# A change to a kernel

A Trainium2 kernel in raw Bass. Each change is traced through the code before it is run; then its result is given, and at the end why.

## The inputs

From the reference program:

~~~python
D_MODEL = 1024
BATCH = 1
SEQ = 128
DEPTH = 1
DEC_BATCH = 1
DEC_SEQ = 512
PAST_LEN = 128
GRID_W = 64
HEAD_DIM = 64
N_Q_HEADS = 8
N_KV_HEADS = 2
GQA_GROUP = N_Q_HEADS // N_KV_HEADS
D_ATTN = N_Q_HEADS * HEAD_DIM
D_KV = N_KV_HEADS * HEAD_DIM
RWKV_HEAD = 64
N_RWKV_HEADS = 8
D_RWKV = N_RWKV_HEADS * RWKV_HEAD
DECAY_LORA = 32
AAA_LORA = 32
GATE_LORA = 96
D_RWKV_IN = 3 * D_RWKV + 2 * DECAY_LORA + 2 * AAA_LORA + GATE_LORA
D_IN = D_ATTN + 2 * D_KV + D_RWKV_IN
D_MIX = D_ATTN + D_RWKV
RWKV_SPLITS = [D_RWKV, 2 * D_RWKV, 3 * D_RWKV, 3 * D_RWKV + 2 * DECAY_LORA, 3 * D_RWKV + 2 * DECAY_LORA + 2 * AAA_LORA]
N_GROUPS = 4
EXPERTS_PER_GROUP = 4
N_EXPERTS = N_GROUPS * EXPERTS_PER_GROUP
TOP_K_FINE = 2
D_EXPERT = 512
Q_BLOCK = 128
ROPE_THETA = 10000.0
NORM_EPS = 1e-6
GN_EPS = 64e-5
DECAY_SCALE = 0.6065306597
kernel_name = 'hymba_gqa_rwkv7_hmoe_diffusion_step'
~~~

The reference program's inputs, by name, type and shape:

~~~text
x_prompt: float32 [1, 128, 1024]
x_sample: float32 [1, 512, 1024]
cache_k: float32 [1, 1, 128, 2, 64]
cache_v: float32 [1, 1, 128, 2, 64]
state_rwkv: float32 [1, 1, 2, 8, 64, 64]
c: float32 [1, 1024]
c_ctx: float32 [1024]
w_mod: float32 [1, 1024, 6144]
b_mod: float32 [1, 6144]
norm1_g: float32 [1, 1024]
norm2_g: float32 [1, 1024]
w_in: float32 [1, 1024, 2528]
mu_shift: float32 [1, 2, 1760]
q_norm_g: float32 [1, 64]
k_norm_g: float32 [1, 64]
w0: float32 [1, 2, 512]
w_lora_up: float32 [1, 2, 32, 512]
a0: float32 [1, 2, 512]
a_lora_up: float32 [1, 2, 32, 512]
g_lora_up: float32 [1, 96, 512]
k_k: float32 [1, 512]
k_a: float32 [1, 512]
r_k: float32 [1, 8, 64]
ln_x_g: float32 [1, 512]
ln_x_b: float32 [1, 512]
w_out: float32 [1, 1024, 1024]
router_c: float32 [1, 1024, 4]
router_c_b: float32 [1, 4]
router_f: float32 [1, 1024, 16]
router_f_b: float32 [1, 16]
exp_gate: float32 [1, 16, 1024, 512]
exp_up: float32 [1, 16, 1024, 512]
exp_down: float32 [1, 16, 512, 1024]
~~~

## The kernel

This version passes the check below. Parts that the changes do not touch are left out, as marked.

~~~python
from contextlib import ExitStack
import numpy as np
import concourse.bass as bass
from concourse import mybir
F32 = mybir.dt.float32
I32 = mybir.dt.int32
ACT = mybir.ActivationFunctionType
ALU = mybir.AluOpType
AX = mybir.AxisListType
P = 128
D = 1024
KT = D // P
T_CTX, T_LAT = 128, 512
T = T_CTX + T_LAT
NTT = T // P
# ... lines 16 to 21 left out
D_RWKV = 512
# ... lines 23 to 26 left out
C = 64
NCH = T // C
DS = 0.6065306597
# ... lines 30 to 41 stand in the diff
BIG = 3.0e38
_CONST = {}
def _const_cols():
    at = 0
    for name, n in (("ident", P), ("sel", 2 * P), ("istack", C), ("upto", 2 * P), ("blockones", P),
# ... lines 47 to 60 stand in the diff
    q = np.arange(P)
    half, pos = q // C, q % C
    put("ident", np.eye(P))
# ... lines 64 to 92 left out
    for g in range(4):
        sel[32 * g, 0] = 1
        sel[32 * g + 1, 1] = 1
# ... lines 96 to 108 stand in the diff
        self.eng, self.sem, self.n = eng, sem, 0
    def __call__(self, ins):
        self.n += 1
        ins.then_inc(self.sem, 1)
        self.eng.wait_ge(self.sem, self.n)
def build(nc, x_prompt, x_sample, cache_k, cache_v, state_rwkv, c, c_ctx, w_mod, b_mod, norm1_g, norm2_g, w_in,
# ... lines 115 to 117 left out
    ctx = ExitStack()
    with ctx:
        phase_sems = []
        def sem(name):
            one = nc.alloc_semaphore(name)
            phase_sems.append(one)
            return one
        top = [0]
        arena = ctx.enter_context(nc.sbuf_tensor("arena", [P, 53000], F32))
        ps = ctx.enter_context(nc.psum_tensor("ps", [P, 8, 512], F32))
        def view(at, *shape):
            n = int(np.prod(shape))
            assert at + n <= 53000, (at, n)
            v = arena[:, at:at + n]
            if len(shape) == 1:
                return v
            names = "abcdef"[:len(shape)]
            return v.rearrange("p (%s) -> p %s" % (" ".join(names), " ".join(names)), **dict(zip(names, shape)))
# ... lines 136 to 139 left out
        const = take(NCONST)
        def cst(name, *shape):
            a, n = _CONST[name]
            v = const[:, a:a + n]
            if len(shape) < 2:
                return v
            names = "abcdef"[:len(shape)]
            return v.rearrange("p (%s) -> p %s" % (" ".join(names), " ".join(names)), **dict(zip(names, shape)))
# ... lines 148 to 158 left out
        LORA_AT = top[0]
# ... lines 160 to 165 left out
        pc_all = take(2, NC4, NCH)
        wsel = take(2, NTT)
        slot_f = take(2, NTT)
# ... lines 169 to 175 stand in the diff
        CB = top[0]
        rws = view(CB, NET, T)
        qk = view(CB + NET * T, NTT, D_ATTN + D_KV)
        vv = view(CB + NET * T + NTT * (D_ATTN + D_KV), NTT, D_KV)
        R = CB + NET * T + NTT * D_QKV
# ... lines 181 to 187 stand in the diff
        shift1 = view(at, 2, D); gain1 = view(at + 2 * D, 2, D); at += 4 * D
        ring = view(at, 3, KT, 512); at += 3 * KT * 512
        hT = view(at, KT, T); at += KT * T
# ... lines 191 to 208 left out
        def chunk_of(what):
            kind, j = what
# ... lines 211 to 219 left out
        ld_const, ld_const2, ld_small, ld_ring0, ld_ring1, ld_ring2 = (
            sem(n) for n in ("ld_const", "ld_const2", "ld_small", "ld_ring0", "ld_ring1", "ld_ring2"))
# ... lines 222 to 248 left out
        sq = qn
# ... lines 250 to 274 left out
        with nc.Block() as block:
            @block.sync
            def _(sp):
                for n, (what, slot) in enumerate(order1):
                    src, w = chunk_of(what)
                    if held_by[what]:
                        kind, j = held_by[what]
                        if kind == "mod":
                            sp.wait_ge(modrow_mm, j + 1)
                        elif kind == "qkv":
                            sp.wait_ge(qkv_mm, 2 * NTT)
                        elif kind == "rw":
                            sp.wait_ge(rw_mm, 2 + 4 * ((j + 1) % 4))
                        else:
                            sp.wait_ge(mod2_mm, j + 1)
                    sp.dma_start(ring[:, slot, :, 0:w], src).then_inc(ld_ring[slot], 16)
                    for tt in TOKENS_AFTER.get(n, ()):
# ... lines 292 to 298 stand in the diff
                sp.dma_start(new_cache_v[0, 0].rearrange("s h d -> s (h d)"), vv[:, 0, :]).then_inc(st_cv, 16)
                sp.dma_start(new_cache_k[0, 0].rearrange("s h d -> s (h d)"), qn[:, 0, 512:640]).then_inc(kc_out, 16)
                sp.wait_ge(st_cv, 16)
                sp.wait_ge(kc_out, 16)
            @block.gpsimd
            def _(pool):
# ... lines 305 to 308 left out
                for dst, src in small:
                    pool.dma_start(dst, src, allow_slow_non_contiguous=True).then_inc(ld_small, 16)
                pool.wait_ge(lora_zero, 1)
                for z in range(2):
                    pool.dma_start(lora_w[32 * z:32 * z + 32, z, :], w_lora_up[0, z]).then_inc(ld_small, 16)
                    pool.dma_start(lora_w[64:65, z, :], w0[0, z].unsqueeze(0)).then_inc(ld_small, 16)
# ... lines 315 to 330 left out
            def _(act):
                for i, v in enumerate((c_ctx, c[0])):
                    act.dma_start(cond[:, 0, i, :], v.rearrange("(p k) -> p k", k=KT)).then_inc(ld_cond, 16)
                act.dma_start(const[:, 0:EARLY_CONST], consts[:, 0:EARLY_CONST]).then_inc(ld_const, 16)
# ... lines 335 to 420 left out
            def _(dve):
# ... lines 422 to 426 left out
                def biased(j):
                    dve.wait_ge(mod_cp, j + 1)
                    row = modrow[0:2, j % 2, :]
# ... lines 430 to 439 left out
                def scaled(tt):
                    cc = 0 if tt == 0 else 1
# ... lines 442 to 448 left out
                def shifted(tt):
                    cc = 0 if tt == 0 else 1
# ... lines 451 to 512 left out
                for n, e in enumerate(E_ORDER):
# ... lines 514 to 531 left out
                    for J in ROW_AT.get(n, ()):
# ... lines 533 to 536 left out
                        row = mrow2[0:2, J % 2, :]
# ... lines 538 to 656 left out
        at = CHM + 8 * NC4 * T
# ... lines 658 to 663 left out
        zrow = view(53000 - D, D)
# ... lines 665 to 671 left out
        z_set, z_done = sem("zrow_set"), sem("zero_done")
# ... lines 673 to 703 left out
        STEPS = NCH
# ... lines 705 to 746 left out
        with nc.Block() as block:
            @block.sync
# ... lines 749 to 760 stand in the diff
                    pool.wait_ge(st_row[u], 16 * NMOD2 // 2)
                pool.memset(zrow, 0.0).then_inc(z_set, 1)
            @block.tensor
# ... lines 764 to 908 left out
            def _(act):
# ... lines 910 to 920 left out
                def key_factors(c4):
                    act.wait_ge(siga_ok, 2 * c4 + 2)
                    for z in range(2):
                        act.activation(part(z, K_, c4), part(z, B_, c4), ACT.Identity, bias=ka1v[:, c4:c4 + 1],
                                       scale=kav[:, c4:c4 + 1]).then_inc(kf_ok, 1)
# ... lines 926 to 1091 left out
            def _(pool):
                nc.clear_and_free_semaphores(phase_sems)
# ... lines 1094 to 1173 left out
        with nc.Block() as block:
            @block.sync
            def _(sp):
# ... lines 1177 to 1181 left out
                for s in range(2, STEPS):
# ... lines 1183 to 1186 left out
                    for k, done in enumerate((d1_mm, l5_mm, d2_mm)):
# ... lines 1188 to 1196 left out
                        else:
                            a4 = k if s in (6, 8) else 3
                            to, src, got = (bonus2, bonus_d, ld_bo) if s < 8 else (attnX, attn_d, ld_at)
# ... lines 1200 to 1207 left out
            def _(pool):
                for s in range(STEPS):
                    if s >= 2:
                        pool.wait_ge(y_mm, s - 1)
                    u = UV[s % 2]
                    for z in range(2):
                        for p in range(2):
                            pool.dma_start(rows(u, 1 - z)[:, z, p * NC4:(p + 1) * NC4], rows(vt, p)[:, chunk_at(z, s)]).then_inc(ld_v[s % 2], 16)
                    for z in range(2):
                        if s or z:
                            pool.wait_ge(u_zero, 2 * s + z)
                        pool.memset(rows(u, z)[:, z], 0.0).then_inc(u_zero, 1)
                    if s == 0:
                        pool.wait_ge(u_zero, 2)
                        pool.memset(states[0], 0.0).then_inc(zeroed, 1)
            @block.tensor
            def _(pe):
# ... lines 1225 to 1235 left out
                def inner(s):
# ... lines 1237 to 1240 left out
                    for p in range(2):
                        for j in range(NC4):
                            h = p * NC4 + j
                            for z in range(2):
                                X = (T1 if z == 0 else T2)[g % 2]
# ... lines 1246 to 1357 left out
                for s in range(STEPS):
                    more = s + 1 < STEPS
# ... lines 1360 to 1399 left out
            def _(act):
# ... lines 1401 to 1416 left out
                for s in range(STEPS):
                    more = s + 1 < STEPS
# ... lines 1419 to 1441 left out
            def _(dve):
# ... lines 1443 to 1483 left out
                for s in range(STEPS):
                    more = s + 1 < STEPS
# ... lines 1486 to 1529 left out
        XS = 53000 - NTT * D
        xs2 = view(XS, NTT, D)
        gate2 = view(XS - 2 * D, 2, D)
# ... lines 1533 to 1537 left out
        wg = [view(RING + j * PIECE, KT, FE) for j in (1, 7, 5)]
        wu = [view(RING + j * PIECE, KT, FE) for j in (2, 3, 6)]
        wd = [view(RING + j * PIECE, 4, D) for j in (8, 4, 0)]
# ... lines 1541 to 1547 stand in the diff
            return exp_up[0][bass.ds(e, 1)].squeeze(0).rearrange("(p k) n -> p k n", p=P)
        def down_of(e):
            return exp_down[0][bass.ds(e, 1)].squeeze(0).rearrange("(p k) n -> p k n", p=P)
# ... lines 1551 to 1557 stand in the diff
        for n in range(NE):
            at, to = sum(CAPQ[:n]), sum(CAPQ[:n + 1])
            FIRST_ROUND.append(at // 4)
            LAST_ROUND.append((to - 1) // 4)
            for r in range(at // 4, (to - 1) // 4 + 1):
                lo, hi = max(at, 4 * r), min(to, 4 * r + 4)
                SEGS[r].append((n, lo - 4 * r, lo - at, hi - lo))
# ... lines 1565 to 1571 stand in the diff
        def rows_landed(r):
            return 16 * sum(len(SEGS[i]) for i in range(r % 2, r + 1, 2))
        lv = [LORA_AT]
        def small_view(*shape):
            v = view(lv[0], *shape)
            lv[0] += int(np.prod(shape))
            assert lv[0] <= LORA_AT + 4 * D_RWKV
            return v
# ... lines 1580 to 1584 left out
        route_w, shift_w = view(COND_AT, 2, KT, NG + NE), view(lv[0], 2, KT, NG + NE)
        E12, prod2 = small_view(2, NTT, NE), small_view(2, NTT, NE)
        mod_cols, base, ssq_half = small_view(2, 2, KT), small_view(2, NG + NE), small_view(2)
# ... lines 1588 to 1597 stand in the diff
             "ld_x5", "ld_mods2", "ld_gate2", "bl_ok", "gm_ok", "gsq_ok", "gv_ok",
             "gs_ok", "yn_ok", "yT_mm", "g_mm", "cat_ok", "mix_mm", "x2_ok",
# ... lines 1600 to 1607 left out
        with nc.Block() as block:
            @block.sync
            def _(sp):
                load_wout(sp, 1)
                for tt in range(NTT):
                    src_x = x_prompt[0] if tt == 0 else x_sample[0, (tt - 1) * P:tt * P, :]
                    sp.dma_start(xs2[:, tt, :], src_x).then_inc(ld_x5, 16)
                for a, i in enumerate((2, 1)):
                    for cc in range(2):
                        sp.dma_start(mod_cols[:, a, cc, :], mod_d[cc, D * i:D * (i + 1)].rearrange("(k p) -> p k", p=P),
                                     allow_slow_non_contiguous=True).then_inc(ld_cols, 16)
                for i, dst, done in ((2, gain2, ld_m2), (1, shift2, ld_m2), (3, gate2, ld_g2b)):
                    for cc in range(2):
                        sp.dma_start(dst[:, cc, :], mod_d[cc, D * i:D * (i + 1)].partition_broadcast(P)).then_inc(done, 16)
                sp.dma_start(wu[0], exp_up[0, FIXED[0]].rearrange("(p k) n -> p k n", p=P)).then_inc(ld_u[0], 16)
# ... lines 1623 to 1633 stand in the diff
                for b, (t0, t1) in enumerate(BATCHES):
                    pool.wait_ge(slot_ok, b + 1)
                    for tt in range(t0, t1):
                        for r in range(2):
                            pool.indirect_dma_start(
                                out=xg_d, out_offset=bass.IndirectOffsetOnAxis(ap=slot_i[:, r * NTT + tt:r * NTT + tt + 1], axis=0),
                                in_=h2[tt], in_offset=None).then_inc(scattered[b], 16)
            @block.scalar
            def _(act):
# ... lines 1643 to 1660 left out
                def x2_turned(tt):
                    act.wait_ge(h2T_mm, 2 * tt + 1)
                    act.activation(h2T_of(tt, 0), ps[:, 6, :].rearrange("p (k t) -> p k t", t=P), ACT.Copy).then_inc(h2T_ok, 1)
                    if tt < NTT - 1:
                        act.wait_ge(h2T_mm, 2 * tt + 2)
                        act.activation(h2T_of(tt, 1), ps[:, 7, :].rearrange("p (k t) -> p k t", t=P), ACT.Copy).then_inc(h2T_ok, 1)
# ... lines 1667 to 1673 left out
                def half_squares(tt, half):
# ... lines 1675 to 1678 left out
                    cols = slice(512 * half, 512 * half + 512)
# ... lines 1680 to 1702 left out
            def _(pe):
# ... lines 1704 to 1749 left out
                def route_logits(tt):
                    cc = 0 if tt == 0 else 1
# ... lines 1752 to 1807 left out
            def _(dve):
# ... lines 1809 to 1855 left out
                def residual(tt, halves=(0, 1)):
                    cc = 0 if tt == 0 else 1
# ... lines 1858 to 1861 left out
                    for half in halves:
                        cols = slice(512 * half, 512 * half + 512)
# ... lines 1864 to 1880 left out
                def normed(tt):
                    cc = 0 if tt == 0 else 1
# ... lines 1883 to 1953 left out
                ch(dve.tensor_copy(offs[:, 0], cst("expert_row")))
# ... lines 1955 to 1972 left out
                ch(dve.tensor_tensor(cnt, offs[:, NTT], cst("expert_row"), ALU.subtract))
                ch(dve.scalar_tensor_tensor(key, cnt, 16.0, cst("tie"), ALU.mult, ALU.add))
                ch(dve.tensor_tensor(sq, key.unsqueeze(1).to_broadcast([P, NE, NE]), key.unsqueeze(2).to_broadcast([P, NE, NE]), ALU.is_gt))
                ch(dve.tensor_reduce(rank, sq, AX.X, ALU.add))
                ch(dve.tensor_tensor(sq, rank.unsqueeze(1).to_broadcast([P, NE, NE]),
# ... lines 1978 to 1994 stand in the diff
            if len(SEGS[r]) == 1:
# ... lines 1996 to 2001 stand in the diff
            @block.sync
            def _(sp):
# ... lines 2004 to 2008 left out
                for _, n, k in order:
                    r = LAST_ROUND[n - 3]
                    e = expert_at(sp, n)
                    if k == 0:
                        sp.wait_ge(g6_mm, r + 1)
                        sp.dma_start(wg[n % 3], gate_of(e)).then_inc(ld_g[n % 3], 16)
                    elif k == 1:
# ... lines 2016 to 2022 stand in the diff
                with sp.If(more > 0):
# ... lines 2024 to 2030 stand in the diff
                            sp.wait_ge(o_gm, j + 1)
                            sp.dma_start(wg[OSLOT], gate_of(e)).then_inc(o_gate, 16)
                            sp.wait_ge(o_um, j + 1)
                            sp.dma_start(wu[OSLOT], up_of(e)).then_inc(o_up, 16)
                            sp.wait_ge(o_ym, j + 1)
                            sp.dma_start(wd[OSLOT], down_of(e)).then_inc(o_down, 16)
            @block.tensor
            def _(pe):
                def x_turn(r):
                    pe.wait_ge(ld_xg[r % 2], rows_landed(r))
                    for k in range(KT):
                        mm = pe.transpose(ps[:, XT0 + k // 4, (k % 4) * P:(k % 4 + 1) * P], xg[r % 2][:, k::KT], ident)
                    mm.then_inc(xgT_mm, 1)
                def gate_up(r):
                    pe.wait_ge(xgT_ok, r + 1)
# ... lines 2046 to 2053 left out
                def h_turn(r):
                    pe.wait_ge(hid_ok, r + 1)
                    for k in range(4):
                        mm = pe.transpose(ps[:, HT, k * P:(k + 1) * P], hid[:, k::4], ident)
                    mm.then_inc(hT6_mm, 1)
                def down(r):
                    for n, _, q0, _ in SEGS[r]:
                        if q0 == 0:
# ... lines 2062 to 2075 stand in the diff
                h_turn(0)
                for r in range(1, NR):
                    gate_up(r)
# ... lines 2079 to 2082 left out
                down(NR - 1)
                pe.wait_ge(over_ok, 1)
                more = n_over(pe)
# ... lines 2086 to 2096 stand in the diff
                            pe.wait_ge(o_xo, j + 1)
                            pe.wait_ge(o_gate, j * 16 + 16)
                            for k in range(KT):
                                mm = pe.matmul(ps[:, GA, :], xgT[:, k, :], wg[OSLOT][:, k, :], start=(k == 0), stop=(k == KT - 1))
                            mm.then_inc(o_gm, 1)
                            pe.wait_ge(o_up, j * 16 + 16)
                            for k in range(KT):
                                mm = pe.matmul(ps[:, UP, :], xgT[:, k, :], wu[OSLOT][:, k, :], start=(k == 0), stop=(k == KT - 1))
                            mm.then_inc(o_um, 1)
                            pe.wait_ge(o_hid, j + 1)
                            for k in range(4):
                                mm = pe.transpose(ps[:, HT, k * P:(k + 1) * P], hid[:, k::4], ident)
                            mm.then_inc(o_ht, 1)
                            pe.wait_ge(o_ho, j + 1)
                            pe.wait_ge(o_down, j * 16 + 16)
# ... lines 2112 to 2115 left out
                            mm.then_inc(o_ym, 1)
            @block.scalar
            def _(act):
                def sigmoid(r):
                    act.wait_ge(g6_mm, r + 1)
                    act.activation(sg, ps[:, GA, :], ACT.Sigmoid).then_inc(sg_ok, 1)
                def x_out(r):
                    act.wait_ge(xgT_mm, r + 1)
                    act.activation(xgT, ps[:, XT0:XT0 + 2, :].rearrange("p b (k t) -> p (b k) t", t=P), ACT.Copy).then_inc(xgT_ok, 1)
# ... lines 2125 to 2172 stand in the diff
            def _(dve):
                ch = Chain(dve, dve6)
                def wide(v, n):
# ... lines 2176 to 2193 stand in the diff
                        ch(dve.scalar_tensor_tensor(ntile, over, float(P * j), ntile, ALU.is_gt, ALU.add))
                    ch(dve.tensor_tensor_scan(incl, one16, ntile, 0.0, ALU.mult, ALU.add))
                    ch(dve.tensor_tensor(ovpos, incl, ntile, ALU.subtract))
# ... lines 2197 to 2199 left out
                def overflow_rows(hot):
                    iota = cst("tile_iota")
# ... lines 2202 to 2205 left out
                    ch(dve.tensor_reduce(over_f[:, 1:1 + NOV], late, AX.X, ALU.add))
                    ch(dve.scalar_tensor_tensor(ovsum, ovpos, -float(P), capE, ALU.mult, ALU.add))
                    ch(dve.tensor_tensor(ovsum, ovsum, cst("expert_row"), ALU.add))
# ... lines 2209 to 2231 stand in the diff
                    ch(dve.tensor_scalar(m1f[:, ts], e2[:, ts], 1.0, None, ALU.add))
# ... lines 2233 to 2238 stand in the diff
                    dve.wait_ge(hsg_ok, r + 1)
# ... lines 2240 to 2305 stand in the diff
        'exp_gate', 'exp_up', 'exp_down']
_OUTS = [((1, T_CTX, D), 'float32'), ((1, T_LAT, D), 'float32'), ((1, 1, T_CTX, NKV, HD), 'float32'),
         ((1, 1, T_CTX, NKV, HD), 'float32'), ((1, 1, 2, 8, HD, HD), 'float32')]
# ... lines 2309 to 2325 left out
~~~

## The check

Each version is built for the chip and then run in the instruction-level simulator with its race detector on. The run must end, and the outputs must be finite and agree with the reference within bounds. A version can fail by a data race, a semaphore race, a deadlock, NaN or inf, wrong values, a read of memory that it has not written, or a refusal by the build. The simulator fills memory that was never written with NaN and refuses most reads of bytes that still belong to an earlier tile.

## Change 1, to the kernel above

~~~diff
--- before.py
+++ after.py
@@ -30,12 +30,15 @@
 NG, EPG, NE = 4, 4, 16
 FE = 512
 QROWS = 32
-CAPQ = (4, 3, 5, 2, 2, 4, 2, 2, 4, 3, 3, 3, 3, 4, 2, 2)
+CAPQ = (4, 3, 5, 2, 2, 4, 2, 2, 4, 3, 3, 3, 3, 2, 2, 4)
 FIXED = (1, 0)
-RANK_OF = (14, 15, 0, 8, 9, 1, 10, 11, 2, 4, 5, 6, 7, 3, 12, 13)
+RANK_OF = (14, 15, 0, 8, 9, 1, 10, 11, 2, 4, 5, 6, 7, 12, 13, 3)
 NR = sum(CAPQ) // 4
 NOV = 12
-SPARE_ROW = NE * T
+TR = T + 3 * QROWS
+SPARE_ROW = NE * TR
+PAD_PARTS, PAD_ROWS = 16, TR // 16
+ASIDE = T + TR
 EPS = 1e-6
 GN_EPS = 64e-5
 GRID_W = 64
@@ -47,14 +50,15 @@
                     ("mask_s", 4 * C), ("eye32", 32), ("eye16", 256),
                     ("rope_c", 4 * HD), ("rope_s", 4 * HD), ("nsel", 40), ("bsel", NTT * P),
                     ("ones", P), ("stricttri", P), ("prio", 4), ("tile_iota", NE), ("expert_row", NE),
-                    ("tie", NE), ("rank_of", NE), ("cap_rows", NE), ("out_row", NE)):
+                    ("tie", NE), ("rank_of", NE), ("cap_rows", NE), ("token", NTT),
+                    ("of_last", 4), ("of_first", 4)):
         _CONST[name] = (at, n)
         at += n
     return at
 NCONST = _const_cols()
 EARLY_CONST = 3 * P
 def const_table():
-    out = np.zeros((P, NCONST), np.float32)
+    out = np.zeros((P, NCONST + 3 * PAD_ROWS), np.float32)
     def put(name, value):
         a, n = _CONST[name]
         out[:, a:a + n] = np.asarray(value, np.float32).reshape(P, n)
@@ -96,13 +100,19 @@
     put("sel", sel)
     put("prio", np.broadcast_to(np.array([4, 3, 2, 1]), (P, 4)))
     put("tile_iota", np.broadcast_to(np.arange(NE), (P, NE)))
-    put("expert_row", np.broadcast_to(np.arange(NE) * T, (P, NE)))
+    put("expert_row", np.broadcast_to(np.arange(NE) * TR, (P, NE)))
     put("tie", np.broadcast_to(np.where(np.arange(NE) < 2, 20000 * (np.arange(NE) - 2), NE - 1 - np.arange(NE)), (P, NE)))
     put("rank_of", np.broadcast_to(np.array(RANK_OF), (P, NE)))
     place = np.argsort(np.array(RANK_OF))
     cap = QROWS * np.array(CAPQ)
     put("cap_rows", np.broadcast_to(cap[place], (P, NE)))
-    put("out_row", np.broadcast_to((np.cumsum(cap) - cap)[place], (P, NE)))
+    put("token", np.arange(P)[:, None] + P * np.arange(NTT))
+    first = np.arange(P)[:, None] < QROWS * np.arange(4)
+    put("of_last", ~first)
+    put("of_first", first * (ASIDE + np.arange(P)[:, None]))
+    pads = out[0:PAD_PARTS, NCONST:].reshape(PAD_PARTS * PAD_ROWS, 3)
+    pads[:, 0] = T + np.arange(TR)
+    out[0:PAD_PARTS, NCONST:] = pads.reshape(PAD_PARTS, 3 * PAD_ROWS)
     return out
 class Chain:
     def __init__(self, eng, sem):
@@ -169,7 +179,7 @@
         COND_AT = top[0]
         cond32 = take(KT, 32)
         vcache = take(P)
-        back_i = ctx.enter_context(nc.sbuf_tensor("back_i", [P, 2 * NTT], I32))
+        add_i = ctx.enter_context(nc.sbuf_tensor("add_i", [P, 5], I32))
         slot_i = ctx.enter_context(nc.sbuf_tensor("slot_i", [P, 2 * NTT], I32))
         plan_i = ctx.enter_context(nc.sbuf_tensor("plan_i", [P, 2 * NE], I32))
         over_i = ctx.enter_context(nc.sbuf_tensor("over_i", [P, 1 + 2 * NOV], I32))
@@ -181,7 +191,8 @@
         attn_d = nc.dram_tensor("attn_scratch", (P, NC4 * T), F32, kind="Internal").ap()
         bonus_d = nc.dram_tensor("bonus_scratch", (P, NC4 * T), F32, kind="Internal").ap()
         xg_d = nc.dram_tensor("gathered_tokens", (SPARE_ROW + P, D), F32, kind="Internal").ap()
-        yg_d = nc.dram_tensor("expert_outputs", ((NR + NOV) * P, D), F32, kind="Internal").ap()
+        sums_d = nc.dram_tensor("token_sums", (ASIDE + P, D), F32, kind="Internal").ap()
+        share_d = nc.dram_tensor("row_shares", (NE * TR, 3), F32, kind="Internal").ap()
         mod_d = nc.dram_tensor("mod_scratch", (2, 4 * D), F32, kind="Internal").ap()
         at = R
         xs = view(at, NTT, D); at += NTT * D
@@ -292,7 +303,7 @@
                         src_x = x_prompt[0] if tt == 0 else x_sample[0, (tt - 1) * P:tt * P, :]
                         sp.dma_start(xs[:, tt, :], src_x).then_inc(ld_x[tt], 16)
                     if n == 5:
-                        sp.dma_start(const[:, EARLY_CONST:], consts[:, EARLY_CONST:]).then_inc(ld_const2, 16)
+                        sp.dma_start(const[:, EARLY_CONST:], consts[:, EARLY_CONST:NCONST]).then_inc(ld_const2, 16)
                 sp.wait_ge(shift_ok, NET)
                 sp.wait_ge(kv_ok, NTT)
                 sp.wait_ge(qn_ok, 1)
@@ -749,12 +760,12 @@
             def _(sp):
                 sp.wait_ge(z_set, 1)
                 for e in range(NE):
-                    sp.dma_start(xg_d[e * T:(e + 1) * T, :].rearrange("(b p) n -> p b n", p=P),
+                    sp.dma_start(xg_d[e * TR:e * TR + T, :].rearrange("(b p) n -> p b n", p=P),
                                  zrow.unsqueeze(1).to_broadcast([P, NTT, D])).then_inc(z_done, 16)
+                    sp.dma_start(share_d[e * TR:(e + 1) * TR, :].rearrange("(p r) c -> p (r c)", p=PAD_PARTS),
+                                 consts[0:PAD_PARTS, NCONST:]).then_inc(z_done, 16)
                 sp.dma_start(xg_d[SPARE_ROW:, :], zrow).then_inc(z_done, 16)
-                sp.dma_start(yg_d[NR * P:, :].rearrange("(b p) n -> p b n", p=P),
-                             zrow.unsqueeze(1).to_broadcast([P, NOV, D])).then_inc(z_done, 16)
-                sp.wait_ge(z_done, 16 * (NE + 2))
+                sp.wait_ge(z_done, 16 * (2 * NE + 1))
             @block.gpsimd
             def _(pool):
                 for u in range(2):
@@ -1541,7 +1552,8 @@
         assert CB + HALF + 4 * D <= RING + PIECE and CB + 2 * HALF <= RING + PIECE and RING + 3 * PIECE <= CHM
         assert CHM + 2 * KT * 512 <= RING + 6 * PIECE and CHM + (NCH + 4) * CHUNK + HALF <= RING + 8 * PIECE
         ld_g, ld_u, ld_d = ([sem(f"{n}_{u}") for u in range(3)] for n in ("ld_gate_w", "ld_up_w", "ld_down_w"))
-        ld_xg, y_st = [sem("ld_xg_0"), sem("ld_xg_1")], sem("y_stored")
+        ld_xg, ld_tok = [sem("ld_xg_0"), sem("ld_xg_1")], sem("ld_token_share")
+        sums_ok, share_ok, shared, added = sem("sums_begun"), sem("shares_ready"), sem("shares_scattered"), sem("rows_added")
         def gate_of(e):
             return exp_gate[0][bass.ds(e, 1)].squeeze(0).rearrange("(p k) n -> p k n", p=P)
         def up_of(e):
@@ -1551,7 +1563,7 @@
         def expert_at(eng, n):
             return eng.value_load(plan_i[0:1, n:n + 1], min_val=0, max_val=NE - 1)
         def row_at(eng, n):
-            return eng.value_load(plan_i[0:1, NE + n:NE + n + 1], min_val=0, max_val=(NE - 1) * T)
+            return eng.value_load(plan_i[0:1, NE + n:NE + n + 1], min_val=0, max_val=(NE - 1) * TR)
         xg = [view(P, D), view(CB + D, D)]
         SEGS = [[] for _ in range(NR)]
         FIRST_ROUND, LAST_ROUND = [], []
@@ -1565,7 +1577,7 @@
         def load_rows(eng, r):
             for n, c0, q0, nq in SEGS[r]:
                 if n < len(FIXED):
-                    src = xg_d[FIXED[n] * T + QROWS * q0:FIXED[n] * T + QROWS * (q0 + nq), :]
+                    src = xg_d[FIXED[n] * TR + QROWS * q0:FIXED[n] * TR + QROWS * (q0 + nq), :]
                 else:
                     src = xg_d[bass.ds(row_at(eng, n) + QROWS * q0, QROWS * nq), :]
                 eng.dma_start(xg[r % 2][QROWS * c0:QROWS * (c0 + nq)], src).then_inc(ld_xg[r % 2], 16)
@@ -1588,10 +1600,10 @@
         Msum, posn = small_view(NTT, NE), small_view(NTT, NE)
         offs = small_view(NTT + 1, NE)
         cnt, ntile, incl, one16, spare = (small_view(NE) for _ in range(5))
-        key, rank, over, capE, outE, ovsum, ovpos = (small_view(NE) for _ in range(7))
+        key, rank, over, capE, ovsum, ovpos = (small_view(NE) for _ in range(6))
         sq, sq2 = small_view(NE, NE), small_view(NE, NE)
         plan_f, over_f = small_view(2, NE), small_view(1 + 2 * NOV)
-        back_f, limit_f = small_view(2, NTT), small_view(2, NTT)
+        share, got, add_f = small_view(2, NTT, 3), small_view(NR + 1, 3), small_view(2)
         (ld_x5, ld_m2, ld_g2b, bl_ok, gm_ok, gsq_ok, gv_ok,
          gs_ok, yn_ok, yT_mm, g_mm, cat_ok, mix_mm, x2_ok, ss_ok, v2_ok, sd2_ok, h2_ok, h2T_mm, h2T_ok, lg_mm,
          ec_ok, ex_ok, d2_ok, e2_ok, m_ok, rank_mm, slot_ok, table_ok, dve5, act5) = (sem(n) for n in (
@@ -1623,11 +1635,16 @@
                 sp.wait_ge(cat_ok, NTT)
                 sp.dma_start(wg[0], exp_gate[0, FIXED[0]].rearrange("(p k) n -> p k n", p=P)).then_inc(ld_g[0], 16)
                 sp.dma_start(wd[0], exp_down[0, FIXED[0]].rearrange("(p k) n -> p k n", p=P)).then_inc(ld_d[0], 16)
+                for tt in range(NTT - 1):
+                    sp.wait_ge(x2_ok, tt + 1)
+                    sp.dma_start(sums_d[tt * P:(tt + 1) * P, :], xs2[:, tt, :]).then_inc(sums_ok, 16)
                 sp.wait_ge(mix_mm, 2 * NTT - 1)
                 sp.dma_start(wg[1], exp_gate[0, FIXED[1]].rearrange("(p k) n -> p k n", p=P)).then_inc(ld_g[1], 16)
                 sp.wait_ge(mix_mm, 2 * NTT)
                 sp.dma_start(wu[1], exp_up[0, FIXED[1]].rearrange("(p k) n -> p k n", p=P)).then_inc(ld_u[1], 16)
                 sp.dma_start(wd[1], exp_down[0, FIXED[1]].rearrange("(p k) n -> p k n", p=P)).then_inc(ld_d[1], 16)
+                sp.wait_ge(x2_ok, NTT)
+                sp.dma_start(sums_d[(NTT - 1) * P:T, :], xs2[:, NTT - 1, :]).then_inc(sums_ok, 16)
                 sp.wait_ge(ld_g2b, 32)
             @block.gpsimd
             def _(pool):
@@ -1978,17 +1995,18 @@
                                      cst("rank_of").unsqueeze(2).to_broadcast([P, NE, NE]), ALU.is_equal))
                 ch(dve.tensor_tensor(sq, sq, cst("tile_iota").unsqueeze(1).to_broadcast([P, NE, NE]), ALU.mult))
                 ch(dve.tensor_reduce(plan_f[:, 0], sq, AX.X, ALU.add))
-                ch(dve.tensor_scalar(plan_f[:, 1], plan_f[:, 0], float(T), None, ALU.mult))
+                ch(dve.tensor_scalar(plan_f[:, 1], plan_f[:, 0], float(TR), None, ALU.mult))
                 dve.tensor_copy(plan_i[:, :], plan_f.rearrange("p a n -> p (a n)")).then_inc(table_ok, 1)
-        yo, hid, xgT, sg, hidT = view(CB, D), view(CB + 2 * D, FE), view(P + D, KT, P), view(P + 2 * D, FE), view(LORA_AT + 4 * D_RWKV, 4, P)
+        yo, gw = [view(CB, D), view(XS + D, D)], view(XS, D)
+        hid, xgT, sg, hidT = view(CB + 2 * D, FE), view(P + D, KT, P), view(P + 2 * D, FE), view(LORA_AT + 4 * D_RWKV, 4, P)
         assert CB + 2 * D + FE <= RING and P + 2 * D + FE <= _CONST["prio"][0] and lv[0] <= LORA_AT + 4 * D_RWKV
-        (xgT_mm, xgT_ok, g6_mm, u6_mm, sg_ok, hsg_ok, hid_ok, hT6_mm, hT6_ok, y6_mm, yo_a, yo_v) = (sem(n) for n in (
-            "xgT_mm", "xgT_ok", "gate_mm", "up_mm", "sig6_ok", "gsig_ok", "hid_ok", "hidT_mm", "hidT_ok", "down_mm",
-            "yo_act", "yo_dve"))
+        (xgT_mm, xgT_ok, g6_mm, u6_mm, sg_ok, hsg_ok, hid_ok, hT6_mm, hT6_ok, y6_mm) = (sem(n) for n in (
+            "xgT_mm", "xgT_ok", "gate_mm", "up_mm", "sig6_ok", "gsig_ok", "hid_ok", "hidT_mm", "hidT_ok", "down_mm"))
+        yo_ok, tok_ok = sem("yo_ok"), sem("tokens_ok")
         over_ok, dve6 = sem("over_ok"), sem("dve6")
-        (o_rows, o_gate, o_up, o_down, o_xt, o_xo, o_gm, o_um, o_sg, o_hs, o_hid, o_ht, o_ho, o_ym, o_ya, o_yv, o_st) = (sem(n) for n in (
+        (o_rows, o_gate, o_up, o_down, o_xt, o_xo, o_gm, o_um, o_sg, o_hs, o_hid, o_ht, o_ho, o_ym, o_gw, o_yv, o_go, o_st) = (sem(n) for n in (
             "o_rows", "o_gate_w", "o_up_w", "o_down_w", "o_turned", "o_turn_ok", "o_gate_mm", "o_up_mm", "o_sig", "o_gsig", "o_hid",
-            "o_hid_mm", "o_hidT", "o_down_mm", "o_y_act", "o_y_dve", "o_stored"))
+            "o_hid_mm", "o_hidT", "o_down_mm", "o_gate_rows", "o_y", "o_go", "o_added"))
         GA, UP, XT0, HT, Y0 = 0, 1, 2, 4, 5
         OSLOT = NE % 3
         def tiles_of(r):
@@ -1996,6 +2014,8 @@
                 return [(0, P, SEGS[r][0][0])]
             w = 64 if SEGS[r][0][3] == 2 else 32
             return [(QROWS * c, w, n) for n, c0, _, nq in SEGS[r] for c in range(c0, c0 + nq, w // QROWS)]
+        def tok_adds(r):
+            return 16 * sum(len(SEGS[i]) for i in range(r))
         def n_over(eng):
             return eng.value_load(over_i[0:1, 0:1], min_val=0, max_val=NOV)
         with nc.Block() as block:
@@ -2016,7 +2036,7 @@
                         sp.wait_ge(u6_mm, r + 1)
                         sp.dma_start(wu[n % 3], up_of(e)).then_inc(ld_u[n % 3], 16)
                     else:
-                        sp.wait_ge(y6_mm, r + 1)
+                        sp.wait_ge(y6_mm, 2 * r + 2)
                         sp.dma_start(wd[n % 3], down_of(e)).then_inc(ld_d[n % 3], 16)
                 sp.wait_ge(over_ok, 1)
                 more = n_over(sp)
@@ -2024,7 +2044,7 @@
                     held = LAST_ROUND[NE - 3]
                     sp.wait_ge(g6_mm, held + 1)
                     sp.wait_ge(u6_mm, held + 1)
-                    sp.wait_ge(y6_mm, held + 1)
+                    sp.wait_ge(y6_mm, 2 * held + 2)
                     with sp.Fori(0, NOV) as j:
                         with sp.If(j < more):
                             e = sp.value_load(over_i[0:1, bass.ds(j + 1, 1)], min_val=0, max_val=NE - 1)
@@ -2062,14 +2082,13 @@
                             pe.wait_ge(ld_d[n % 3], 16 * (n // 3 + 1))
                     pe.wait_ge(hT6_ok, r + 1)
                     if r:
-                        pe.wait_ge(yo_a, r)
-                        pe.wait_ge(yo_v, r)
+                        pe.wait_ge(yo_ok, 2 * r)
                     for half in range(2):
                         for k in range(4):
                             for c, m, n in tiles_of(r):
                                 mm = pe.matmul(ps[c:c + m, Y0 + half, :], hidT[:, k, c:c + m], wd[n % 3][:, k, half * 512:(half + 1) * 512],
                                                start=(k == 0), stop=(k == 3))
-                    mm.then_inc(y6_mm, 1)
+                        mm.then_inc(y6_mm, 1)
                 x_turn(0)
                 gate_up(0)
                 x_turn(1)
@@ -2086,11 +2105,10 @@
                 with pe.If(more > 0):
                     for one in (o_gm, o_um, o_ym):
                         pe.nop().then_inc(one, 1)
-                    pe.wait_ge(yo_a, NR)
-                    pe.wait_ge(yo_v, NR)
+                    pe.wait_ge(yo_ok, 2 * NR)
                     with pe.Fori(0, NOV) as j:
                         with pe.If(j < more):
-                            pe.wait_ge(o_rows, j * 16 + 16)
+                            pe.wait_ge(o_rows, j * 32 + 32)
                             for k in range(KT):
                                 mm = pe.transpose(ps[:, XT0 + k // 4, (k % 4) * P:(k % 4 + 1) * P], xg[0][:, k::KT], ident)
                             mm.then_inc(o_xt, 1)
@@ -2125,48 +2143,46 @@
                 def h_out(r):
                     act.wait_ge(hT6_mm, r + 1)
                     act.activation(hidT, ps[:, HT, :].rearrange("p (k t) -> p k t", t=P), ACT.Copy).then_inc(hT6_ok, 1)
-                def y_out(r):
-                    act.wait_ge(y6_mm, r + 1)
-                    if r:
-                        act.wait_ge(y_st, 16 * r)
-                    act.activation(yo[:, 0:512], ps[:, Y0, :], ACT.Copy).then_inc(yo_a, 1)
-                    act.wait_ge(yo_a, r + 1)
-                    act.wait_ge(yo_v, r + 1)
-                    act.dma_start(yg_d[r * P:(r + 1) * P, :], yo).then_inc(y_st, 16)
+                def load_tokens(r):
+                    for n, c0, q0, nq in SEGS[r]:
+                        if n < len(FIXED):
+                            src = share_d[FIXED[n] * TR + QROWS * q0:FIXED[n] * TR + QROWS * (q0 + nq), :]
+                        else:
+                            src = share_d[bass.ds(row_at(act, n) + QROWS * q0, QROWS * nq), :]
+                        act.dma_start(got[QROWS * c0:QROWS * (c0 + nq), r], src).then_inc(ld_tok, 16)
                 x_out(0)
                 load_rows(act, 2)
                 sigmoid(0)
                 x_out(1)
                 load_rows(act, 3)
                 h_out(0)
+                act.wait_ge(shared, 32 * NTT)
+                load_tokens(0)
+                load_tokens(1)
                 for r in range(1, NR):
                     sigmoid(r)
                     if r + 1 < NR:
                         x_out(r + 1)
                     if r + 3 < NR:
                         load_rows(act, r + 3)
-                    y_out(r - 1)
                     h_out(r)
-                y_out(NR - 1)
-                act.wait_ge(y_st, 16 * NR)
+                    if r + 1 < NR:
+                        load_tokens(r + 1)
                 act.wait_ge(over_ok, 1)
                 more = n_over(act)
                 with act.If(more > 0):
+                    act.wait_ge(yo_ok, 2 * NR)
                     with act.Fori(0, NOV) as j:
                         with act.If(j < more):
-                            row = act.value_load(over_i[0:1, bass.ds(j + 1 + NOV, 1)], min_val=0, max_val=SPARE_ROW)
+                            row = act.value_load(over_i[0:1, bass.ds(j + 1 + NOV, 1)], min_val=0, max_val=SPARE_ROW - P)
                             act.dma_start(xg[0], xg_d[bass.ds(row, P), :]).then_inc(o_rows, 16)
+                            act.dma_start(got[:, NR], share_d[bass.ds(row, P), :]).then_inc(o_rows, 16)
                             act.wait_ge(o_xt, j + 1)
                             act.activation(xgT, ps[:, XT0:XT0 + 2, :].rearrange("p b (k t) -> p (b k) t", t=P), ACT.Copy).then_inc(o_xo, 1)
                             act.wait_ge(o_gm, j + 2)
                             act.activation(sg, ps[:, GA, :], ACT.Sigmoid).then_inc(o_sg, 1)
                             act.wait_ge(o_ht, j + 1)
                             act.activation(hidT, ps[:, HT, :].rearrange("p (k t) -> p k t", t=P), ACT.Copy).then_inc(o_ho, 1)
-                            act.wait_ge(o_ym, j + 2)
-                            act.activation(yo[:, 0:512], ps[:, Y0, :], ACT.Copy).then_inc(o_ya, 1)
-                            act.wait_ge(o_ya, j + 1)
-                            act.wait_ge(o_yv, j + 1)
-                            act.dma_start(yg_d[bass.ds(j * P + NR * P, P), :], yo).then_inc(o_st, 16)
                             act.wait_ge(o_st, j * 16 + 16)
                             act.activation(sg[:, 0:1], sg[:, 0:1], ACT.Copy)
             @block.vector
@@ -2176,18 +2192,11 @@
                     return v.unsqueeze(1).to_broadcast([P, n, v.shape[1]])
                 def tall(v, n):
                     return v.unsqueeze(2).to_broadcast([P, v.shape[1], n])
-                def lookup(dst, by_expert):
-                    ch(dve.tensor_tensor(prod2.rearrange("p r t e -> p (r t) e"), E12.rearrange("p r t e -> p (r t) e"),
-                                         wide(by_expert, 2 * NTT), ALU.mult))
-                    ch(dve.tensor_reduce(dst.rearrange("p r t -> p (r t)"), prod2.rearrange("p r t e -> p (r t) e"), AX.X, ALU.add))
                 def overflow_table():
                     iota = cst("tile_iota")
                     ch(dve.tensor_tensor(sq, tall(rank, NE), wide(iota, NE), ALU.is_equal))
                     ch(dve.tensor_tensor(sq, sq, wide(cst("cap_rows"), NE), ALU.mult))
                     ch(dve.tensor_reduce(capE, sq, AX.X, ALU.add))
-                    ch(dve.tensor_tensor(sq, tall(rank, NE), wide(iota, NE), ALU.is_equal))
-                    ch(dve.tensor_tensor(sq, sq, wide(cst("out_row"), NE), ALU.mult))
-                    ch(dve.tensor_reduce(outE, sq, AX.X, ALU.add))
                     ch(dve.tensor_tensor(over, cnt, capE, ALU.subtract))
                     ch(dve.tensor_scalar(ntile, over, 0.0, None, ALU.is_gt))
                     for j in range(1, NTT):
@@ -2209,23 +2218,9 @@
                     ch(dve.tensor_tensor(late, hot, wide(ovsum, NOV), ALU.mult))
                     ch(dve.tensor_reduce(over_f[:, 1 + NOV:], late, AX.X, ALU.add))
                     ch(dve.scalar_tensor_tensor(over_f[:, 1 + NOV:], iota[:, 0:NOV], float(P), over_f[:, 1 + NOV:], ALU.mult, ALU.add))
-                    ch(dve.tensor_scalar(over_f[:, 1 + NOV:], over_f[:, 1 + NOV:], float(SPARE_ROW), None, ALU.min))
+                    ch(dve.tensor_scalar(over_f[:, 1 + NOV:], over_f[:, 1 + NOV:], float(SPARE_ROW - P), None, ALU.min))
                     ch(dve.tensor_copy(over_f[:, 0:1], incl[:, NE - 1:NE]))
                     dve.tensor_copy(over_i[:, :], over_f).then_inc(over_ok, 1)
-                def result_rows():
-                    ch(dve.tensor_tensor(outE, outE, cst("expert_row"), ALU.subtract))
-                    ch(dve.tensor_tensor(capE, capE, cst("expert_row"), ALU.add))
-                    ch(dve.scalar_tensor_tensor(ovsum, ovpos, float(P), capE, ALU.mult, ALU.subtract))
-                    ch(dve.tensor_scalar(ovsum, ovsum, float(NR * P), None, ALU.add))
-                    ch(dve.tensor_tensor(ovsum, ovsum, outE, ALU.subtract))
-                    lookup(limit_f, capE)
-                    ch(dve.tensor_tensor(limit_f, slot_f, limit_f, ALU.is_ge))
-                    lookup(back_f, ovsum)
-                    ch(dve.tensor_tensor(limit_f, limit_f, back_f, ALU.mult))
-                    lookup(back_f, outE)
-                    ch(dve.tensor_tensor(back_f, back_f, limit_f, ALU.add))
-                    ch(dve.tensor_tensor(back_f, back_f, slot_f, ALU.add))
-                    ch(dve.tensor_copy(back_i[:, :], back_f.rearrange("p r t -> p (r t)")))
                 def weigh(t0, t1):
                     ts = slice(t0, t1)
                     ch(dve.tensor_reduce(gsum[:, ts], expc[:, ts], AX.X, ALU.add))
@@ -2233,6 +2228,26 @@
                     ch(dve.tensor_tensor(m1f[:, ts], m1f[:, ts], gsum[:, ts], ALU.mult))
                     ch(dve.reciprocal(wsel[:, 0, ts], m1f[:, ts]))
                     ch(dve.tensor_tensor(wsel[:, 1, ts], wsel[:, 0, ts], e2[:, ts], ALU.mult))
+                def shares():
+                    ch(dve.memset(share, 0.0))
+                    ch(dve.tensor_copy(share[:, :, :, 0], cst("token").unsqueeze(1).to_broadcast([P, 2, NTT])))
+                    ch(dve.tensor_copy(share[:, :, 0, 1], wsel[:, :, 0]))
+                    dve.tensor_copy(share[:, :, 1:, 2], wsel[:, :, 1:]).then_inc(share_ok, 1)
+                def gate_rows(r):
+                    ch(dve.tensor_scalar(gw, gate2[:, 0, :], got[:, r, 1:2], None, ALU.mult))
+                    ch(dve.scalar_tensor_tensor(gw, gate2[:, 1, :], got[:, r, 2:3], gw, ALU.mult, ALU.add))
+                def tokens(r):
+                    dve.wait_ge(ld_tok, 16 * sum(len(SEGS[i]) for i in range(r + 1)))
+                    if r > 1:
+                        dve.wait_ge(added, tok_adds(r - 1))
+                    b, at = SEGS[r][0][3], 2 * (r % 2)
+                    ch(dve.tensor_copy(add_f[:, 0:1], got[:, r, 0:1]))
+                    if b < 4:
+                        ch(dve.tensor_scalar(add_f[:, 1:2], got[:, r, 0:1], cst("of_last")[:, b:b + 1], cst("of_first")[:, b:b + 1], ALU.mult, ALU.add))
+                        dve.tensor_copy(add_i[:, at:at + 2], add_f).then_inc(tok_ok, 1)
+                    else:
+                        dve.tensor_copy(add_i[:, at:at + 1], add_f[:, 0:1]).then_inc(tok_ok, 1)
+                    gate_rows(r)
                 def hidden(r):
                     dve.wait_ge(sg_ok, r + 1)
                     dve.tensor_tensor(sg, sg, ps[:, GA, :], ALU.mult).then_inc(hsg_ok, 1)
@@ -2240,66 +2255,89 @@
                     dve.wait_ge(u6_mm, r + 1)
                     dve.tensor_tensor(hid, sg, ps[:, UP, :], ALU.mult).then_inc(hid_ok, 1)
                 def y_out(r):
-                    dve.wait_ge(y6_mm, r + 1)
-                    if r:
-                        dve.wait_ge(y_st, 16 * r)
-                    dve.tensor_copy(yo[:, 512:], ps[:, Y0 + 1, :]).then_inc(yo_v, 1)
+                    for half in range(2):
+                        cols = slice(512 * half, 512 * half + 512)
+                        dve.wait_ge(y6_mm, 2 * r + half + 1)
+                        if r > 1:
+                            dve.wait_ge(added, tok_adds(r - 1))
+                        dve.tensor_tensor(yo[r % 2][:, cols], ps[:, Y0 + half, :], gw[:, cols], ALU.mult).then_inc(yo_ok, 1)
+                weigh(0, NTT)
+                shares()
+                dve.wait_ge(sums_ok, 16 * NTT)
                 hidden(0)
                 hot = overflow_table()
                 for r in range(1, NR):
+                    tokens(r - 1)
                     hidden(r)
+                    y_out(r - 1)
                     if r == 1:
                         overflow_rows(hot)
-                    if r == 2:
-                        result_rows()
-                        weigh(0, NTT)
-                    y_out(r - 1)
+                tokens(NR - 1)
                 y_out(NR - 1)
                 dve.wait_ge(over_ok, 1)
                 more = n_over(dve)
                 with dve.If(more > 0):
+                    dve.wait_ge(added, tok_adds(NR))
                     with dve.Fori(0, NOV) as j:
                         with dve.If(j < more):
+                            dve.wait_ge(o_rows, j * 32 + 32)
+                            dve.tensor_copy(add_i[:, 4:5], got[:, NR, 0:1]).then_inc(o_gw, 1)
+                            dve.tensor_scalar(gw, gate2[:, 0, :], got[:, NR, 1:2], None, ALU.mult).then_inc(o_gw, 1)
                             dve.wait_ge(o_sg, j + 1)
                             dve.tensor_tensor(sg, sg, ps[:, GA, :], ALU.mult).then_inc(o_hs, 1)
+                            dve.wait_ge(o_gw, j * 3 + 2)
+                            dve.scalar_tensor_tensor(gw, gate2[:, 1, :], got[:, NR, 2:3], gw, ALU.mult, ALU.add).then_inc(o_gw, 1)
+                            dve.wait_ge(o_gw, j * 3 + 3)
                             dve.wait_ge(o_hs, j + 1)
                             dve.wait_ge(o_um, j + 2)
                             dve.tensor_tensor(hid, sg, ps[:, UP, :], ALU.mult).then_inc(o_hid, 1)
                             dve.wait_ge(o_ym, j + 2)
-                            dve.tensor_copy(yo[:, 512:], ps[:, Y0 + 1, :]).then_inc(o_yv, 1)
-        yA, yB = view(CB, NTT, D), view(CB + NTT * D, NTT, D)
-        got, y7, st7, dve7 = [sem(f"gathered_{tt}") for tt in range(NTT)], sem("y7"), sem("st7"), sem("dve7")
-        first7 = sem("first7")
-        with nc.Block() as block:
+                            dve.tensor_tensor(yo[0][:, 0:512], ps[:, Y0, :], gw[:, 0:512], ALU.mult).then_inc(o_yv, 1)
+                            dve.tensor_tensor(yo[0][:, 512:], ps[:, Y0 + 1, :], gw[:, 512:], ALU.mult).then_inc(o_yv, 1)
             @block.gpsimd
             def _(pool):
+                def add_rows(index, n, u):
+                    return pool.indirect_dma_start(out=sums_d, out_offset=bass.IndirectOffsetOnAxis(ap=add_i[0:n, index:index + 1], axis=0),
+                                                   in_=yo[u][0:n, :], in_offset=None, compute_op=ALU.add)
+                pool.wait_ge(share_ok, 1)
                 for tt in range(NTT):
-                    for r, dst in enumerate((yA, yB)):
+                    for r in range(2):
                         pool.indirect_dma_start(
-                            out=dst[:, tt, :], out_offset=None, in_=yg_d,
-                            in_offset=bass.IndirectOffsetOnAxis(ap=back_i[:, r * NTT + tt:r * NTT + tt + 1], axis=0)).then_inc(got[tt], 16)
-            @block.vector
-            def _(dve):
-                ch = Chain(dve, dve7)
-                for tt in range(NTT):
-                    cc = 0 if tt == 0 else 1
-                    dve.wait_ge(got[tt], 32)
-                    dve.wait_ge(first7, tt + 1)
-                    ch(dve.scalar_tensor_tensor(yA[:, tt, :], yB[:, tt, :], wsel[:, 1, tt:tt + 1], yA[:, tt, :], ALU.mult, ALU.add))
-                    ch(dve.tensor_tensor(yA[:, tt, :], yA[:, tt, :], gate2[:, cc, :], ALU.mult))
-                    dve.tensor_tensor(yA[:, tt, :], yA[:, tt, :], xs2[:, tt, :], ALU.add).then_inc(y7, 1)
+                            out=share_d, out_offset=bass.IndirectOffsetOnAxis(ap=slot_i[:, r * NTT + tt:r * NTT + tt + 1], axis=0),
+                            in_=share[:, r, tt, :], in_offset=None).then_inc(shared, 16)
+                pool.wait_ge(sums_ok, 16 * NTT)
+                for r in range(NR):
+                    pool.wait_ge(tok_ok, r + 1)
+                    pool.wait_ge(yo_ok, 2 * r + 2)
+                    if r:
+                        pool.wait_ge(added, tok_adds(r))
+                    b, at = SEGS[r][0][3], 2 * (r % 2)
+                    add_rows(at, QROWS * b, r % 2).then_inc(added, 16)
+                    if b < 4:
+                        pool.wait_ge(added, tok_adds(r) + 16)
+                        add_rows(at + 1, P, r % 2).then_inc(added, 16)
+                pool.wait_ge(over_ok, 1)
+                more = n_over(pool)
+                with pool.If(more > 0):
+                    pool.wait_ge(added, tok_adds(NR))
+                    pool.memset(spare[:, 1:2], 0.0).then_inc(o_go, 1)
+                    with pool.Fori(0, NOV) as j:
+                        with pool.If(j < more):
+                            pool.wait_ge(o_go, j + 1)
+                            pool.wait_ge(o_yv, j * 2 + 2)
+                            pool.tensor_tensor(spare[:, 0:1], gate2[:, 0, 0:1], gate2[:, 1, 0:1], ALU.add).then_inc(o_go, 1)
+                            add_rows(4, P, 0).then_inc(o_st, 16)
+                pool.wait_ge(added, tok_adds(NR))
+        st7 = sem("st7")
+        with nc.Block() as block:
+            @block.sync
+            def _(sp):
+                sp.dma_start(y_prompt[0], sums_d[0:P, :], max_dma_last_dim=4096).then_inc(st7, 16)
+                sp.dma_start(y_sample[0, 0:2 * P, :], sums_d[P:3 * P, :], max_dma_last_dim=4096).then_inc(st7, 16)
+                sp.wait_ge(st7, 48)
             @block.scalar
             def _(act):
-                for tt in range(NTT):
-                    act.wait_ge(got[tt], 32)
-                    act.activation(yA[:, tt, :], yA[:, tt, :], ACT.Copy, scale=wsel[:, 0, tt:tt + 1]).then_inc(first7, 1)
-            @block.sync
-            def _(sp):
-                for tt in range(NTT):
-                    sp.wait_ge(y7, tt + 1)
-                    dst = y_prompt[0] if tt == 0 else y_sample[0, (tt - 1) * P:tt * P, :]
-                    sp.dma_start(dst, yA[:, tt, :]).then_inc(st7, 16)
-                sp.wait_ge(st7, 16 * NTT)
+                act.dma_start(y_sample[0, 2 * P:, :], sums_d[3 * P:T, :], max_dma_last_dim=4096).then_inc(st7, 16)
 _INS = ['x_prompt', 'x_sample', 'cache_k', 'cache_v', 'state_rwkv', 'c', 'c_ctx', 'w_mod', 'b_mod', 'norm1_g',
         'norm2_g', 'w_in', 'mu_shift', 'q_norm_g', 'k_norm_g', 'w0', 'w_lora_up', 'a0', 'a_lora_up', 'g_lora_up',
         'k_k', 'k_a', 'r_k', 'ln_x_g', 'ln_x_b', 'w_out', 'router_c', 'router_c_b', 'router_f', 'router_f_b',
~~~

### Trace

1. The diff, hunk by hunk.
- Constants: `CAPQ`, `RANK_OF`, `TR`, `SPARE_ROW`, `PAD_*`, `ASIDE`; the table gains `token`, `of_last`, `of_first` and pad columns past `NCONST`.
- Buffers: `back_i` goes, `add_i` [P,5] comes; `yg_d` becomes `sums_d` and `share_d`.
- Zero block: `xg_d` stride `TR`, `share_d` filled with pads, `z_done` count.
- Small views: `share`, `got`, `add_f` replace `outE`, `back_f`, `limit_f`.
- Phase 5 sync: `xs2` stored to `sums_d` on `sums_ok`.
- Phase 6: two `yo`, `gw` over `xs2`, `yo_ok`, `tok_ok`, `ld_tok`, `shared`, `added`; `y6_mm` counts halves; Pool scatters shares and adds rows into `sums_d`.
- Overflow loop: `o_gw`, `o_go`, `o_rows` by 32.
- Phase 7: three DRAM to DRAM copies on `st7`.

2. Does the new plan still split into at most two segments per round? `CAPQ` sums to 48, so `NR` = 12. Segment widths per round: r0 4; r1 3+1; r2 4; r3 2+2; r4 4; r5 2+2; r6 4; r7 3+1; r8 2+2; r9 1+3; r10 2+2; r11 4. Lengths are 1,2,1,2,1,2,1,2,2,2,2,1, in all 19. Pool issues one add when `b` is 4 and two when `b < 4`, matching `tok_adds`.

3. Are row indices in range? `TR` = 640+96 = 736 = 16*46, so the pad reshape fits. `SPARE_ROW` is 11776. An overflow tile starts at a multiple of 32 below 640, hence at most 608 within its expert; the last is 15*736+608 = 11648, exactly `SPARE_ROW - P`. Pad tokens run from 640 to 1375, and `ASIDE` = 1376 with P rows after it. All lie in `sums_d`.

4. Can one add name a destination twice? The Trainium skill, "DMA: Bandwidth & Descriptors", says duplicates in one accumulating scatter lose additions. An expert names a token once, and its pad rows are T+row, distinct. In a shared round the first add covers `QROWS * b` rows; the second sends those same partitions to `ASIDE + p` through `of_first` and the rest to their tokens through `of_last`. Each add is unique within itself.

5. Are adds ordered among themselves? r=0: no wait, first add takes `added` to 16. r=1: waits 16, adds to 32, waits `tok_adds(1) + 16` = 32, adds to 48. r=2: waits `tok_adds(2)` = 48. Last, r=11: waits 16*18 = 288, ends at 304. Only one add is in flight at a time, so each full count names finished DMAs.

6. Are `yo`, `gw` and `add_i` reused safely? `y_out(r)` and `tokens(r)` wait `tok_adds(r - 1)`, so rounds up to r-2 have read `yo[r % 2]` and `add_i` at `2 * (r % 2)`. For r=2 that is 16, round 0. `gw` and `yo[1]` overlie `xs2` tiles 0 and 1; `dve.wait_ge(sums_ok, 16 * NTT)` stands before both, and five stores give 80. `gate_rows` follows `ch` operations placed after the preceding `y_out`, on the same in-order Vector queue. This closes.

7. Are the share rows complete before `got` reads them? Pads land under `z_done`: 16 row-zero stores, 16 pad stores, 1 spare = 33, times 16, matching `16 * (2 * NE + 1)`. Pool issues ten scatters, `shared` = 160, and Scalar runs `act.wait_ge(shared, 32 * NTT)` = 160 first. The contents are ready.

8. Does the wait on `ld_tok` say which load finished? Scalar runs `load_tokens(0)` and `load_tokens(1)` back to back. That is one DMA for round 0 and two for round 1, all with `.then_inc(ld_tok, 16)`. Vector's `tokens(0)` waits `16 * sum(len(SEGS[i]) for i in range(1))` = 16. Three DMAs, 48 increments, can be in flight against that wait. No line on Scalar waits between the first load and the next two.

9. Does the queue order them? The same Trainium skill page says HWDGE completion is not FIFO per issuing engine, and that two DMAs in flight sharing a semaphore let an early count be met by the later one's engine increments. The wait for 16 can therefore be met by parts of round 1's loads while `got[:, 0]` is incomplete. The next Vector line, `ch(dve.tensor_copy(add_f[:, 0:1], got[:, r, 0:1]))`, then reads it.

10. Is round 0 the only place? `tokens(1)` waits 16*3 = 48. `load_tokens(2)` follows `h_out(1)`, which needs `hidden(1)`, which follows `tokens(0)` but not `tokens(1)`. So round 2's load may add to the count while round 1's have not all landed. In a middle trip, r=6, `tokens(6)` waits 16*10 = 160, and `load_tokens(7)` needs only `hidden(6)`, placed before `tokens(6)`. The fault recurs. By contrast `ld_xg` is split by parity, and the next load on one parity follows `x_out`, hence `xgT_mm`, hence the earlier wait.

11. Are the pad rows of `sums_d` written before an add reads them? Stores cover rows 0 to 639 only. An add into row 640 or above, or `ASIDE + p`, is a read-modify-write of DRAM nothing filled. Round 1 certainly does this, since its second add sends 96 partitions to `ASIDE`. The final copies read rows 0 to 639 only, so no output carries it; NaN on the way is possible. It comes after `tok_ok` and `yo_ok`, later than step 8's wait.

12. Remaining places. `y6_mm` by halves: `wd` reload waits `2 * r + 2`; Tensor waits `yo_ok` 2r before reusing the banks; both balance. In overflow, `o_rows` gets two DMAs per trip and both are awaited at 32(j+1). `got` reuse there is held by `o_st`. In phase 7 three copies give `st7` = 48 and sync waits for 48. `x2_ok` increments stand in omitted lines. The change in small views is +71-36 = 35 floats; its total cannot be formed.

13. Weighing. Adds, scatters and buffer reuse close. The first fault met is the shared `ld_tok`, whose wait of 16 has three unordered DMAs behind it; the missing order is present on every schedule, though stale data depends on timing. The uninitialised accumulate is the second risk. The forecast is a semaphore race reported at `tokens(0)`'s wait.

Verdict before the run: it fails with a semaphore race (chance of passing: 27 in 100).

### Result

The version failed with a semaphore race.

~~~text
SemaphoreRace: DVE (I-9270) waits for semaphore $161 ld_token_share >= 16, which can be met by Activation (I-8658) (incremented it to 16) and also by Activation (I-8673) (incremented it to 48): on hardware the wait may pass after either.
~~~

## Trying a fix

Steps 8 to 10 found this fault. `ld_token_share` is `ld_tok`; the DVE wait for 16 is the one in `tokens(0)`. The Activation increment to 16 is round 0's load, and the one to 48 is the second load of round 1, which nothing holds back.

~~~diff
--- before.py
+++ after.py
@@ -1553,5 +1553,5 @@
         assert CHM + 2 * KT * 512 <= RING + 6 * PIECE and CHM + (NCH + 4) * CHUNK + HALF <= RING + 8 * PIECE
         ld_g, ld_u, ld_d = ([sem(f"{n}_{u}") for u in range(3)] for n in ("ld_gate_w", "ld_up_w", "ld_down_w"))
-        ld_xg, ld_tok = [sem("ld_xg_0"), sem("ld_xg_1")], sem("ld_token_share")
+        ld_xg, ld_tok = [sem("ld_xg_0"), sem("ld_xg_1")], [sem("ld_token_share_0"), sem("ld_token_share_1")]
         sums_ok, share_ok, shared, added = sem("sums_begun"), sem("shares_ready"), sem("shares_scattered"), sem("rows_added")
         def gate_of(e):
@@ -2150,5 +2150,5 @@
                         else:
                             src = share_d[bass.ds(row_at(act, n) + QROWS * q0, QROWS * nq), :]
-                        act.dma_start(got[QROWS * c0:QROWS * (c0 + nq), r], src).then_inc(ld_tok, 16)
+                        act.dma_start(got[QROWS * c0:QROWS * (c0 + nq), r], src).then_inc(ld_tok[r % 2], 16)
                 x_out(0)
                 load_rows(act, 2)
@@ -2238,5 +2238,5 @@
                     ch(dve.scalar_tensor_tensor(gw, gate2[:, 1, :], got[:, r, 2:3], gw, ALU.mult, ALU.add))
                 def tokens(r):
-                    dve.wait_ge(ld_tok, 16 * sum(len(SEGS[i]) for i in range(r + 1)))
+                    dve.wait_ge(ld_tok[r % 2], rows_landed(r))
                     if r > 1:
                         dve.wait_ge(added, tok_adds(r - 1))
~~~

`load_tokens(r + 1)` follows `h_out(r)`, which needs `hidden(r)`, which Vector runs after `tokens(r - 1)`. So each load on one parity comes after the previous wait on it, and `rows_landed(r)` counts all loads so far on that parity. One more semaphore is taken. The first fault may have hidden the accumulate into rows of `sums_d` from 640 up, which nothing writes; if the simulator refuses that read, the run fails. Otherwise a pass is more likely. Chance of passing: 66 in 100.

The patched version passed the check.

The pass confirms that the race on `ld_tok` is gone; the patched version was not run on a chip. The patch cures the fault and gives up no overlap, only one more semaphore. The forecast's "which nothing writes" is too strong: no store fills those rows of `sums_d`, but the adds write them. A store there remains to be added, and one over rows 640 to 735 of each expert in `xg_d`, which the zero block no longer covers and an overflow tile can read.

## Why change 1 failed

Among DMA loads that share a semaphore, as here, an increment outside a wait's count is safe only if ordered after the wait or after the increments counted. Round 1's loads are ordered after neither, and the Trainium skill's DMA page says that completion is not FIFO per issuing engine. Before the change no token loads existed, and each `y_st` store followed a wait for the previous one. A chip could be harmed too (not run): the page reports stale reads, and `got` supplies scatter rows and gate weights.

The trace in hindsight. Steps 8 and 9 decided it, and they hold. Recounted: 12 rounds, 19 segments, 160 at `tokens(6)`, adds ending at 304, `z_done` at 33 times 16, and 71 less 36 floats.

Step 11's second doubt, adds into rows of `sums_d` that no store filled, also stands in the patched version, which leaves it alone. It did not fail the check; those rows are outside the final copies. Step 12 left `x2_ok` increments and the small-view total to omitted lines. The pass shows that the printed assertions on `lv[0]` hold, and that the simulator found no fault in the waits on `x2_ok`. No step noticed that rows 640 to 735 of each expert in `xg_d` are no longer filled; step 3 checked only that their indices are in range.

To carry over. When a change adds a stream of DMA loads on one semaphore with a running-total wait, list the loads that can be issued before each wait is passed. If a later round's load is among them, and nothing orders its increments after the ones that the wait counts, the count does not show that the earlier one landed.
